# A change to a kernel

A Trainium2 kernel in raw Bass. Each change is traced through the code before it is run; then its result is given, and at the end why.

## The inputs

From the reference program:

~~~python
D_MODEL = 1024
BATCH = 1
SEQ = 1024
DEPTH = 2
DEC_BATCH = 1
DEC_SEQ = 32
PAST_LEN = 512
CHUNK = 64
N_A_LAYERS = DEPTH // 2
N_B_LAYERS = DEPTH - N_A_LAYERS
HEAD_DIM = 128
N_HEADS_A = D_MODEL // HEAD_DIM
N_KV_A = 2
GROUP_A = N_HEADS_A // N_KV_A
D_ATT = N_HEADS_A * HEAD_DIM
N_IDX_HEADS = 8
IDX_DIM = 64
TOPK_MAX = 256
IDX_SCALE = (N_IDX_HEADS * IDX_DIM) ** -0.5
N_HEADS_B = D_MODEL // HEAD_DIM
D_ATT_B = N_HEADS_B * HEAD_DIM
D_FF = 4 * D_MODEL
BLOCK_Q = 128
ALPHA = (2.0 * DEPTH) ** 0.25
BETA = (8.0 * DEPTH) ** -0.25
LN_EPS = 1e-5
FORGET_BIAS_INIT = 2.0
A_IN = D_ATT + 2 * N_KV_A * HEAD_DIM + N_IDX_HEADS * IDX_DIM + IDX_DIM + N_IDX_HEADS
A_SPLITS = (D_ATT,
            D_ATT + N_KV_A * HEAD_DIM,
            D_ATT + 2 * N_KV_A * HEAD_DIM,
            D_ATT + 2 * N_KV_A * HEAD_DIM + N_IDX_HEADS * IDX_DIM,
            D_ATT + 2 * N_KV_A * HEAD_DIM + N_IDX_HEADS * IDX_DIM + IDX_DIM)
B_KV_IN = 2 * D_ATT_B + N_HEADS_B
def setup_inputs(seed: int = 0) -> dict:
    key = jax.random.key(seed)
    ks = jax.random.split(key, 20)
    def nrm(k, shape, s):
        return jax.random.normal(k, shape, jnp.float32) * s
    v0, v1 = A_SPLITS[1], A_SPLITS[2]
    a_col_scale = jnp.ones((A_IN,), jnp.float32).at[v0:v1].set(BETA)
    b_col_scale = jnp.concatenate([jnp.ones((D_ATT_B,), jnp.float32),
                                   jnp.full((D_ATT_B,), BETA, jnp.float32),
                                   jnp.full((N_HEADS_B,), 0.5, jnp.float32)])
    inputs = {}
    inputs['x_prompt'] = nrm(ks[0], (BATCH, SEQ, D_MODEL), 1.0)
    inputs['x_sample'] = nrm(ks[1], (DEC_BATCH, DEC_SEQ, D_MODEL), 1.0)
    inputs['cache_a_k'] = nrm(ks[2], (N_A_LAYERS, DEC_BATCH, PAST_LEN, N_KV_A, HEAD_DIM), 1.0)
    inputs['cache_a_v'] = nrm(ks[3], (N_A_LAYERS, DEC_BATCH, PAST_LEN, N_KV_A, HEAD_DIM), BETA)
    inputs['cache_a_kidx'] = nrm(ks[4], (N_A_LAYERS, DEC_BATCH, PAST_LEN, IDX_DIM), 1.0)
    inputs['cache_b_k'] = nrm(ks[5], (DEC_BATCH, PAST_LEN, N_HEADS_B, HEAD_DIM), 1.0)
    inputs['cache_b_v'] = nrm(ks[6], (DEC_BATCH, PAST_LEN, N_HEADS_B, HEAD_DIM), BETA)
    inputs['cache_b_logf'] = jax.nn.log_sigmoid(FORGET_BIAS_INIT + nrm(ks[7], (DEC_BATCH, PAST_LEN, N_HEADS_B), 0.5))
    inputs['w_a_in'] = nrm(ks[8], (N_A_LAYERS, D_MODEL, A_IN), D_MODEL ** -0.5) * a_col_scale
    inputs['w_a_o'] = nrm(ks[9], (N_A_LAYERS, D_ATT, D_MODEL), BETA * D_ATT ** -0.5)
    inputs['w_b_kv'] = nrm(ks[10], (D_MODEL, B_KV_IN), D_MODEL ** -0.5) * b_col_scale
    inputs['b_b_f'] = FORGET_BIAS_INIT + nrm(ks[11], (N_HEADS_B,), 0.5)
    inputs['w_b_q'] = nrm(ks[12], (N_B_LAYERS, D_MODEL, D_ATT_B), D_MODEL ** -0.5)
    inputs['w_b_o'] = nrm(ks[13], (N_B_LAYERS, D_ATT_B, D_MODEL), BETA * D_ATT_B ** -0.5)
    inputs['w_up'] = nrm(ks[14], (DEPTH, D_MODEL, D_FF), D_MODEL ** -0.5)
    inputs['w_down'] = nrm(ks[15], (DEPTH, D_FF, D_MODEL), BETA * D_FF ** -0.5)
    inputs['ln_g'] = 1.0 + nrm(ks[16], (DEPTH, 2, D_MODEL), 0.02)
    inputs['ln_b'] = nrm(ks[17], (DEPTH, 2, D_MODEL), 0.02)
    return inputs
def setup_inputs(seed=0):
    import zlib
    import numpy as np
    out = dict(_drawn_inputs(seed))
    spreads = {}
    factors = {'cache_a_k': 2.667, 'cache_b_k': 3.385, 'cache_b_logf': 8.0}
    for name, (base, spread) in spreads.items():
        noise = np.random.default_rng([zlib.crc32(name.encode()), seed]).standard_normal(out[name].shape)
        drawn = base * np.exp(spread * noise) if base else spread * noise
        out[name] = __import__('jax').numpy.asarray(drawn.astype(out[name].dtype))
    for name, factor in factors.items():
        out[name] = (out[name] * factor).astype(out[name].dtype)
    return out
~~~

## The kernel

This version passes the check below. Parts that the changes do not touch are left out, as marked.

~~~python
from contextlib import ExitStack
import numpy as np
import concourse.bass as bass
from concourse import mybir
F32 = mybir.dt.float32
F32R = mybir.dt.float32r
ALU = mybir.AluOpType
ACT = mybir.ActivationFunctionType
AX_X = mybir.AxisListType.X
P = 128
D = 1024
KT = D // P
SEQ, NEW, PAST = 1024, 32, 512
TOK = SEQ + NEW
TT = SEQ // P + 1
ST = TT - 1
HEADS, HD = 8, 128
# ... lines 18 to 36 left out
def width_of(t):
    return PAST + NEW if t == ST else P * (t + 1)
def key0_of(t):
    return S0 if t == ST else 0
def wait_apart(engine, sem, value, passed):
    engine.wait_ge(sem, value)
    engine.sem_inc(passed, 1)
class Group:
    def __init__(self, tiles, banks):
        self.tiles, self.banks = tiles, banks
# ... lines 47 to 51 left out
    def at(self, t):
# ... lines 53 to 73 left out
class Phase:
# ... lines 75 to 83 left out
    def ps(self, name, shape):
        return self.ctx.enter_context(self.nc.psum_tensor(f"{self.name}_{name}", shape, F32))
# ... lines 86 to 106 left out
def refill(nc, name, ident, grp, xh, xl, source, residual=None, y=None, gain=None, shift=None, keep=None, last=False,
           ahead=None, along=None):
    tiles = grp.tiles
    TN = len(tiles)
    with Phase(nc, name) as ph:
# ... lines 112 to 118 left out
        if norm:
            fed, centred, scaled, shifted = (ph.sem(n) for n in ("fed", "centred", "scaled", "shifted"))
            params, vec, root = ph.sem("params"), ph.sem("vec"), ph.sem("root")
            aggregated, varied, inverted = (ph.sem(n) for n in ("aggregated", "varied", "inverted"))
            up = ph.ps("up", [P, 2, 2, 512])
            summed = ph.sb("summed", [P, 2, D])
            cent = ph.sb("cent", [P, 2, D])
            done = ph.sb("done", [P, 2, D])
# ... lines 127 to 141 left out
        def _(sp):
# ... lines 143 to 147 left out
            if source != "sbuf":
                for t in range(TN):
                    if t >= 2:
                        sp.wait_ge(vec if norm else turned, 1 + 3 * (t - 2) if norm else t - 1)
                    sp.dma_start(rows[:rows_of(tiles[t]), t % 2], residual(tiles[t])).then_inc(rin[t % 2], 16)
# ... lines 153 to 164 left out
        if norm:
            @block.gpsimd
            def _(pool):
                pool.wait_ge(params, 32)
                for t in range(TN):
                    r = rows_of(tiles[t])
                    pool.wait_ge(scaled, t + 1)
# ... lines 172 to 175 left out
                    nc.gpsimd.tensor_tensor(done[:r, t % 2], cent[:r, t % 2], shifts[:r], ALU.add).then_inc(shifted, 1)
                    pool.wait_ge(shifted, t + 1)
                    pool.dma_start(keep(tiles[t]), done[:r, t % 2]).then_inc(kept[t % 2], 16)
# ... lines 179 to 188 left out
        def _(pe):
            def feed(t):
# ... lines 191 to 193 left out
                for j in range(KT):
                    mm = nc.tensor.transpose(up[:r, t % 2, j // 4, j % 4 * P:(j % 4 + 1) * P],
                                             y[:, j, grp.at(tiles[t])], ident[:])
                mm.then_inc(fed, 1)
            def turn(t):
# ... lines 199 to 205 left out
                for j in range(KT):
                    mm = nc.tensor.transpose(back[:, t % 2, j // 4, j % 4 * P:j % 4 * P + r],
                                             src(t)[:r, j * P:(j + 1) * P], ident[:r, :r])
                mm.then_inc(turned, 1)
# ... lines 210 to 224 left out
        def _(act):
# ... lines 226 to 229 left out
            def scale(t):
                r, s = rows_of(tiles[t]), t % 2
                act.wait_ge(centred, t + 1)
                act.wait_ge(inverted, t + 1)
                nc.scalar.mul(cent[:r, s], cent[:r, s], small[:r, s, 2:3]).then_inc(scaled, 1)
            def high_of(t):
                act.wait_ge(turned, t + 1)
                nc.scalar.copy(fm(xh, t), bank(t)).then_inc(high, 1)
# ... lines 238 to 250 left out
        def _(dve):
            def low_of(t):
                dve.wait_ge(high, t + 1)
                nc.vector.tensor_tensor(fm(xl, t), bank(t), fm(xh, t).bitcast(F32), ALU.subtract).then_inc(low, 1)
            for t in range(TN + 3):
# ... lines 256 to 262 left out
                if norm and 1 <= t <= TN:
                    r1, s1 = rows_of(tiles[t - 1]), (t - 1) % 2
                    dve.wait_ge(root, t)
                    nc.vector.reciprocal(small[:r1, s1, 2:3], small[:r1, s1, 1:2]).then_inc(inverted, 1)
# ... lines 267 to 274 left out
                if norm and t < TN:
                    dve.wait_ge(vec, 3 * t + 1)
                    for c in range(2):
                        nc.vector.bn_stats(stats[:r, s, c], summed[:r, s, c * 512:(c + 1) * 512]).then_inc(vec, 1)
# ... lines 279 to 287 left out
class Ring:
# ... lines 289 to 293 left out
        self.full = False
    def fill_from(self, ph, weights, first=0):
# ... lines 296 to 301 left out
    def split_high(self, act, s):
        act.wait_ge(self.first_in, 32)
        self.nc.scalar.copy(self.wh[:, s], self.raw[:, s]).then_inc(self.first_high, 1)
# ... lines 305 to 313 left out
        self.full = False
        return (self.raw, self.wh, self.wl, [ph.sem(f"weights_in{s}") for s in range(2)], ph.sem("weights_high"),
                ph.sem("weights_low"), spared)
def project(nc, name, grp, ring, xh, xl, weights, ident=None, first=0, blocks=KT, last_cols=P, y=None, fm=None, turns=None,
            beside=None, along=None):
    wv = weights.rearrange("(k p) n -> p k n", p=P)
    NB, G = grp.banks, grp.g
    LOOK_AHEAD = 3
    with Phase(nc, name) as ph:
# ... lines 323 to 345 left out
        segments, at, so_far = [], 0, 0
        if beside:
            segments.append((0, beside.blocks, None, 0))
            at = beside.blocks
        for turn0, count, stores in turns or []:
# ... lines 351 to 353 left out
            at, so_far = turn0 + count, so_far + count
# ... lines 355 to 365 left out
        def load(sp, n, s):
            sp.wait_ge(low, n + 1)
            if isinstance(n, int) and n == blocks - 1 and last_cols < P:
                at = (first + n) * P
                sp.dma_start(raw[:, s].rearrange("p (k n) -> p k n", k=KT)[:, :, 0:last_cols],
                             wv[:, :, at:at + last_cols]).then_inc(win[s], 16)
            else:
                sp.dma_start(raw[:, s].rearrange("p (k n) -> p k n", k=KT),
                             wv[:, :, bass.ds((n + first) * P, P)]).then_inc(win[s], 16)
        @block.sync
        def _(sp):
            if spared:
                for s in range(2):
                    sp.sem_inc(win[s], 16)
# ... lines 380 to 415 left out
        def _(pool):
            pool.sem_inc(low, 2 + spared)
            def split_low(n, s):
                pool.wait_ge(high, n + 1)
                nc.gpsimd.tensor_tensor(wl[:, s], raw[:, s], wh[:, s].bitcast(F32), ALU.subtract).then_inc(low, 1)
# ... lines 421 to 432 left out
        def _(pe):
            pe.sem_inc(multiplied, 2)
            if beside:
                beside.begin(pe)
            def multiply(n, s):
# ... lines 438 to 440 left out
                done, every = 0, NB * KT // max(1, len(units))
                for g in range(NB):
                    for k in range(KT):
                        for part, (w, x) in enumerate(((wh, xh), (wh, xl), (wl, xh))):
                            mm = nc.tensor.matmul(acc[:, s, g, 0:G], w[:, s, k * P:(k + 1) * P],
                                                  x[:, k, g * G:(g + 1) * G], start=k == 0 and part == 0,
                                                  stop=k == KT - 1 and part == 2)
                        if k == KT - 1:
                            if g < NB - 1 and y is None:
                                mm.then_inc(group, 1)
                            if g == NB - 1:
                                mm.then_inc(multiplied, 1)
# ... lines 453 to 457 left out
            def turn(n, s, m):
                if beside and isinstance(m, int) and m == 0:
                    beside.end(pe)
                for t in range(TT):
# ... lines 462 to 469 left out
                    mm = nc.tensor.transpose(tb[:r, t // 4 % 2, t % 4 * P:(t % 4 + 1) * P],
                                             stage[:, s, t * P:t * P + r], ident[:])
                    if t in (3, 7, 8):
                        mm.then_inc(turned, 1)
# ... lines 474 to 481 left out
        def split_high(act, n, s):
            act.wait_ge(win[s], n // 2 * 16 + 16 if isinstance(n, int) else (n - s) * 8 + 16)
            act.wait_ge(multiplied, n + 1)
            nc.scalar.copy(wh[:, s], raw[:, s]).then_inc(high, 1)
        def take(engine, copy, n, s, stores, m_less_n):
            engine.wait_ge(stored[s], n // 2 * 32 + 32 if isinstance(n, int) else (n - s) * 16 + 32)
            for g in range(NB):
# ... lines 489 to 492 left out
                copy(stage[:, s, g * G:(g + 1) * G], acc[:, s, g, 0:G]).then_inc(staged if g < NB - 1 else taken, 1)
# ... lines 494 to 502 left out
        def start_stages(engine):
            engine.sem_inc(rowed, 1)
            for s in range(2):
                engine.sem_inc(stored[s], 32)
                engine.sem_inc(tstored[s], 32)
        @block.scalar
        def _(act):
            if not beside:
                if spared:
                    act.sem_inc(high, spared)
                whole_range("scalar", act, spared, blocks - spared, lambda n, s: split_high(act, n, s))
                return
            act.sem_inc(taken, 2)
# ... lines 516 to 527 left out
        def _(dve):
# ... lines 529 to 531 left out
            dve.sem_inc(taken, 2)
# ... lines 533 to 546 left out
class TurnedCaches:
    FROM, EACH, SLOTS = 3, 2, 4
# ... lines 549 to 556 left out
        self.tiles = [ph.sb(f"cache{j}", [P, PAST // P, rows.shape[1] * rows.shape[2]])
                      for j, (rows, _, _) in enumerate(self.jobs)]
        self.stage = ph.sb("stage", [P, self.SLOTS, PAST])
        self.bank = ph.ps("bank", [P, 2, 512])
    def after(self, t):
        if t < self.FROM:
            return ()
        at = (t - self.FROM) * self.EACH
        return range(min(at, len(self.heads)), min(at + self.EACH, len(self.heads)))
    def load(self, sp):
        for j, (rows, _, _) in enumerate(self.jobs):
            sp.dma_start(self.tiles[j][:], rows.rearrange("(t p) h d -> p t (h d)", p=P)).then_inc(self.loaded[j], 16)
    def turn(self, pe, n):
# ... lines 570 to 573 left out
        for t in range(PAST // P):
            mm = self.nc.tensor.transpose(self.bank[:w, n % 2, t * P:(t + 1) * P],
                                          self.tiles[j][:, t, h * w:(h + 1) * w], self.ident[:])
        mm.then_inc(self.turned, 1)
    def take(self, act, n):
# ... lines 579 to 582 left out
        self.nc.scalar.copy(self.stage[:w, n % self.SLOTS], self.bank[:w, n % 2]).then_inc(self.copied, 1)
# ... lines 584 to 590 left out
class Indexer:
    TILES = [2, ST, 3, 4, 5, 6, 7]
# ... lines 593 to 610 left out
    def distance(self, t):
        at = (ST - 1) * P - (PAST if t == ST else t * P)
        return self.minus[:, at:at + width_of(t)]
    def prepare(self, ph, fm, wtok):
# ... lines 615 to 619 left out
        with Phase(nc, "ready") as p:
# ... lines 621 to 631 left out
            def _(sp):
                qrows = fm[A_QI * P:(A_QI + 4) * P].rearrange("(h d) c -> d h c", d=IDX_D)
                krows = fm[A_KI * P:A_KI * P + IDX_D]
                for half in range(2):
                    at = slice(half * 64, half * 64 + 64)
                    sp.dma_start(kraw[at], krows).then_inc(k_in, 16)
                    sp.dma_start(qraw[at, :, 0:QN], qrows[:, :, self.Q0:SEQ]).then_inc(q_in, 16)
                    sp.dma_start(qraw[at, :, QN:QN + NEW], qrows[:, :, SN:KEYS]).then_inc(q_in, 16)
# ... lines 640 to 643 left out
            def _(pool):
# ... lines 645 to 649 left out
                nc.gpsimd.tensor_tensor(kll[:], kraw[:], khh[:].bitcast(F32), ALU.subtract).then_inc(kready, 1)
                pool.wait_ge(kready, 1)
            @block.scalar
            def _(act):
                act.wait_ge(k_in, 32)
                nc.scalar.copy(khh[:], kraw[:]).then_inc(khigh, 1)
# ... lines 656 to 660 left out
                for h in range(IDX_H):
                    if h >= 2:
                        act.wait_ge(qready, h - 1)
                    nc.scalar.copy(qtmp[64:128, h % 2].bitcast(F32R), qraw[64:128, h]).then_inc(qcopied, 1)
                    nc.scalar.copy(qhl[0:64, h, 0:QN + NEW], qraw[0:64, h]).then_inc(qcopied, 1)
                act.wait_ge(qcopied, 2 * IDX_H)
            @block.vector
            def _(dve):
# ... lines 669 to 671 left out
                nc.vector.tensor_scalar(left, minus[:], -1.0, None, ALU.mult).then_inc(measured, 1)
                dve.wait_ge(measured, 2)
                nc.vector.tensor_tensor(minus[:], minus[:], left, ALU.min).then_inc(measured, 1)
                for h in range(IDX_H):
                    dve.wait_ge(qcopied, 2 * h + 1)
                    nc.vector.tensor_tensor(qhl[64:128, h, 0:QN + NEW], qraw[64:128, h], qtmp[64:128, h % 2],
                                            ALU.subtract).then_inc(qready, 1)
                dve.wait_ge(qready, IDX_H)
                dve.wait_ge(measured, 3)
    def mix_into(self, ph):
        self.rel = ph.sb("rel", [P, 2, SEQ])
        self.dots = ph.ps("dots", [P, 2, 512])
# ... lines 684 to 686 left out
    def end(self, pe):
        pe.wait_ge(self.rectified, len(self.list))
    def score(self, pe, n):
        i, t, h = self.list[n]
        wd, k0, q = width_of(t), key0_of(t), self.q_of(t)
        if n >= 1:
            pe.wait_ge(self.rectified, n)
        for a in range(0, wd, 512):
            b = min(a + 512, wd)
            for part, k in enumerate((self.khh, self.kll)):
                mm = self.nc.tensor.matmul(self.dots[:, a // 512, 0:b - a], self.qhl[:, h, q:q + P],
                                           k[:, k0 + a:k0 + b], start=part == 0, stop=part == 1)
        mm.then_inc(self.multiplied, 1)
    def weigh(self, act, n):
        i, t, h = self.list[n]
        rel = self.rel[:, n % 2, 0:width_of(t)]
# ... lines 703 to 705 left out
        self.nc.scalar.activation(rel, self.dots[:].rearrange("p a b -> p (a b)")[:, 0:width_of(t)], ACT.Relu
# ... lines 707 to 709 left out
    def add(self, pool, n):
        i, t, h = self.list[n]
        rel, score = self.rel[:, n % 2, 0:width_of(t)], self.bias[t]
# ... lines 713 to 718 left out
    def choose(self, dve):
        nc, steps = self.nc, self.steps
        for t in (0, 1):
            steps.up(nc.vector.tensor_copy(self.bias[t], self.distance(t)))
            dve.wait_ge(self.step, steps.n)
            steps.up(nc.vector.memset(self.bias[t][0:CHUNK, width_of(t) - CHUNK:width_of(t)], -BIG))
# ... lines 725 to 729 left out
    def choose_tiles(self, dve, which):
        nc, steps, step = self.nc, self.steps, self.step
        tiles = [self.TILES[i] for i in which]
        best = [self.best[:, j] for j in range(len(which))]
        scores = [self.bias[t] for t in tiles]
        rest = [self.left[:, j, 0:width_of(t)] for j, t in enumerate(tiles)]
        rounds = [(TOPK_STREAM if t == ST else TOPK) // 8 - 1 for t in tiles]
# ... lines 737 to 743 left out
        for j, t in enumerate(tiles):
            if t != ST:
                wd = width_of(t)
                seen[j] = steps.up(nc.vector.memset(scores[j][0:CHUNK, wd - CHUNK:wd], BARRED))
        each(every, lambda j: nc.vector.max(best[j], scores[j]))
        each(every, lambda j: nc.vector.match_replace(rest[j], best[j], scores[j], TAKEN))
        def loop(js, count):
            n0, width = steps.n, len(js)
            with dve.Fori(0, count) as r:
                for i, j in enumerate(js):
                    wait_apart(dve, step, r * (2 * width) + n0 + i + 1 - width, self.passed)
                    nc.vector.max(best[j], rest[j]).then_inc(step, 1)
                for i, j in enumerate(js):
                    wait_apart(dve, step, r * (2 * width) + n0 + i + 1, self.passed)
                    nc.vector.match_replace(rest[j], best[j], rest[j], TAKEN).then_inc(step, 1)
            steps.n += 2 * width * count
            for i, j in enumerate(js):
                seen[j] = steps.n - width + i + 1
        both = min(rounds)
# ... lines 763 to 767 left out
        each(every, lambda j: nc.vector.tensor_tensor(rest[j], rest[j], scores[j], ALU.not_equal))
        each(every, lambda j: nc.vector.tensor_scalar(rest[j], rest[j], BIG, -BIG, ALU.mult, ALU.add))
        each(every, lambda j: nc.vector.tensor_tensor(scores[j], rest[j], self.distance(tiles[j]), ALU.add))
        dve.wait_ge(step, steps.n)
class ForgetGates:
    def __init__(self, nc, ident, fm, b_f, cache_logf, out_prompt, out_sample, minus_c, ctok):
        self.nc, self.ident, self.fm, self.b_f, self.cache_logf = nc, ident, fm, b_f, cache_logf
        self.out_prompt, self.out_sample, self.minus_c, self.ctok = out_prompt, out_sample, minus_c, ctok
        self.steps = {("sync", 1): self.load, ("sync", "end"): self.store,
# ... lines 777 to 779 left out
    def mix_into(self, ph):
# ... lines 781 to 788 left out
        self.bank = ph.ps("bank", [P, 2, 512])
        self.fin, self.ready, self.acts, self.summed, self.turned, self.copied, self.kept = (
            ph.sem(n) for n in ("f_in", "ready", "acts", "summed", "turned_gates", "copied", "kept"))
# ... lines 792 to 811 left out
    def then(self, dve, instruction, signal=None):
        self.s.up(instruction)
        dve.wait_ge(self.s.sem, self.s.n)
        if signal is not None:
            dve.sem_inc(signal, 1)
    def before_exp(self, dve):
# ... lines 818 to 822 left out
        then(dve, nc.vector.tensor_scalar(e[:], z[:], -1.0, None, ALU.mult))
        then(dve, nc.vector.tensor_tensor(e[:], e[:], z[:], ALU.max), self.ready)
    def before_ln(self, dve):
# ... lines 826 to 831 left out
        then(dve, nc.vector.tensor_tensor(r[:], r[:], e[:], ALU.mult))
    def sum_up(self, dve):
# ... lines 834 to 837 left out
        then(dve, nc.vector.tensor_tensor(d[:], d[:], e[:], ALU.mult))
        then(dve, nc.vector.tensor_scalar(u[:], u[:], 1.0, None, ALU.is_gt))
        then(dve, nc.vector.tensor_tensor(u[:], u[:], r[:], ALU.mult))
        then(dve, nc.vector.tensor_tensor(u[:], u[:], self.lnu[:], ALU.mult))
        then(dve, nc.vector.tensor_tensor(u[:], u[:], d[:], ALU.add))
        then(dve, nc.vector.tensor_tensor(logf[:], z[:], u[:], ALU.subtract))
        then(dve, nc.vector.tensor_copy(stream[:, PAST:], logf[:, SEQ:TOK]))
        then(dve, nc.vector.tensor_tensor_scan(c[:, 0:SEQ], ones[:], logf[:, 0:SEQ], 0.0, ALU.mult, ALU.add))
        then(dve, nc.vector.tensor_tensor_scan(c[:, S0:KEYS], ones[:, 0:PAST + NEW], stream[:], 0.0, ALU.mult,
                                               ALU.add), self.summed)
        nc.vector.tensor_scalar(self.mc[:], c[:], -1.0, None, ALU.mult).then_inc(self.copied, 1)
    def turn(self, pe):
        nc, bank, ident = self.nc, self.bank, self.ident
        pe.wait_ge(self.summed, 1)
        for n in range(2):
            for t in range(TT):
# ... lines 854 to 856 left out
                mm = nc.tensor.transpose(bank[:r, n, t * HEADS:(t + 1) * HEADS], src, ident[:HEADS, :HEADS])
        mm.then_inc(self.turned, 1)
    def take_rows(self, dve):
        nc, bank = self.nc, self.bank
        dve.wait_ge(self.turned, 1)
        for n, to in enumerate((self.ltok, self.ctok)):
# ... lines 863 to 866 left out
        dve.wait_ge(self.copied, 3)
def attend(nc, name, ident, grp, o, fmq, q0, fmk, v_prompt, v_past, v_new, bias=None, minus_c=None, ctok=None):
    sparse = bias is not None
    QW = (grp.cols + P - 1) // P * P
    VT = KEYS // P + 1
    order = sorted(grp.tiles, key=width_of)
    U = len(order)
# ... lines 874 to 879 stand in the diff
        q_parts.append((grp.at(ST), slice(SN, KEYS)))
    Q, K, V = range(3)
    PREPARING = (5, 6, 8)
    with Phase(nc, name) as ph:
        qraw, kraw, vraw = ph.sb("qraw", [P, grp.cols]), ph.sb("kraw", [P, KEYS]), ph.sb("vraw", [P, VT, HD])
        qh, ql = (ph.sb(n, [P, 2, QW], F32R) for n in ("qh", "ql"))
        kh, kl = (ph.sb(n, [P, 2, KEYS], F32R) for n in ("kh", "kl"))
        vhl = ph.sb("vhl", [P, 2, VT, 2, HD], F32R)
        part_sum = ph.sb("part_sum", [P, 2, HD])
        qscale, slope = ph.sb("qscale", [P, HEADS]), ph.sb("slope", [P, HEADS])
        prob = ph.sb("prob", [P, 2, WIDE])
        pth, ptl = (ph.sb(n, [P, 2, KT, P], F32R) for n in ("pth", "ptl"))
        top, shift = ph.sb("top", [P, 2]), ph.sb("shift", [P, 2])
        total, inverse = ph.sb("total", [P, TS]), ph.sb("inverse", [P, TS])
        if not sparse:
            minus = ph.sb("minus", [P, 2, KEYS])
# ... lines 896 to 902 stand in the diff
        multiplied, biased, row_top, shifted, raised = (
            ph.sem(n) for n in ("multiplied", "biased", "row_top", "shifted", "raised"))
        turned, thigh, tlow, summed, inverted, half_scaled, scaled = (
            ph.sem(n) for n in ("turned", "thigh", "tlow", "summed", "inverted", "half_scaled", "scaled"))
        CONSTANTS = 1 + 2 * (QW > grp.cols) + 2 * HEADS + 3 * (not sparse)
        loads = (16 * len(q_parts), 16, 48)
        def unit(n):
            return n % NU // U, order[n % NU % U]
        def slot(n, pair):
            if not sparse:
                return unit(n)[0]
            if isinstance(pair, int):
                return (pair + n // NU) // 2
# ... lines 916 to 921 stand in the diff
                return []
            jobs = []
            if not (last and s == 1):
                if sparse and i == U - 2:
                    jobs = [(Q, s + 1, 1 - s)]
                elif not sparse and i in PREPARING:
                    jobs = [(PREPARING.index(i), s + 1, 1 - s)]
# ... lines 929 to 931 left out
        def done(engine, sem, unit_no, first, u0):
            if not (first and unit_no < 0):
                engine.wait_ge(sem, u0 + unit_no + 1)
# ... lines 935 to 944 left out
        def _(sp):
            def load(what, head):
                if not (isinstance(head, int) and head == 0):
                    wait_apart(sp, lows[what], head, passed)
                if what == Q:
                    for to, at in q_parts:
                        sp.dma_start(qraw[:, to], fmq[bass.ds(q0 + head * P, P), at]).then_inc(loaded[Q], 16)
                elif what == K:
                    sp.dma_start(kraw[:], fmk[bass.ds(head * P, P)]).then_inc(loaded[K], 16)
                else:
                    cols = bass.ds(head * P, P)
# ... lines 956 to 964 left out
            def body(u0, pair, first, last):
                for s in range(2):
                    if not sparse:
                        if not first:
                            sp.wait_ge(biased, u0 + (s + 1) * U - NU)
                        sp.dma_start(minus[:, s], minus_c[bass.ds(pair * 2 + s, 1)].rearrange("a k -> (a k)")
                                     .partition_broadcast(P)).then_inc(c_in[s], 16)
                    for n in range(s * U, (s + 1) * U):
                        for what, ahead, _ in prepared(n, first, last):
# ... lines 974 to 976 left out
        def _(pool):
# ... lines 978 to 991 left out
            def low(what, head, s):
                pool.wait_ge(highs[what], head + 1)
                to, raw, high = ((ql[:, s, 0:grp.cols], qraw, qh[:, s, 0:grp.cols]), (kl[:, s], kraw, kh[:, s]),
                                 (vhl[:, s, :, 1], vraw, vhl[:, s, :, 0]))[what]
                nc.gpsimd.tensor_tensor(to, raw[:], high.bitcast(F32), ALU.subtract).then_inc(lows[what], 1)
            for what in (Q, K, V):
                low(what, 0, 0)
            def body(u0, pair, first, last):
                for n in range(NU):
                    for what, ahead, s in prepared(n, first, last):
# ... lines 1002 to 1004 left out
        def _(pe):
            pe.wait_ge(constants, CONSTANTS)
            def scores(n, u0, pair, first):
                s, t = unit(n)
# ... lines 1009 to 1015 left out
                done(pe, biased, n - 2, first, u0)
                wd, k0, q = width_of(t), key0_of(t), slice(grp.start[t], grp.start[t] + P)
                ks = slot(n, pair)
                for a in range(0, wd, 512):
                    b = min(a + 512, wd)
                    to = logits[:, n % 2, a // 512, 0:b - a]
                    parts = ((qh, kh), (ql, kh), (qh, kl))
                    masked = not sparse and b == wd
                    for i, (x, y) in enumerate(parts):
                        mm = nc.tensor.matmul(to, x[:, s, q], part(y, ks)[:, k0 + a:k0 + b], start=i == 0,
                                              stop=i == 2 and not masked)
                    if masked:
                        m = rows_of(t)
                        mm = nc.tensor.matmul(logits[:, n % 2, a // 512, b - a - m:b - a], one[:], later[:, 0:m],
                                              start=False, stop=True)
                mm.then_inc(multiplied, 1)
            def turn(n, u0, first):
# ... lines 1033 to 1042 stand in the diff
                s, t = unit(n)
                wd, v0 = width_of(t), key0_of(t) // P
                if not sparse and n % U == 0:
                    pe.wait_ge(lows[V], (pair * 2 + s if n >= 0 else pair * 2 - 2 + s) + 1)
                elif sparse and n == 0:
                    pe.wait_ge(lows[V], 1 if isinstance(pair, int) and pair < 2 else
                               2 if isinstance(pair, int) else pair)
                done(pe, tlow, n, first, u0)
                done(pe, scaled, n - 2, first, u0)
# ... lines 1052 to 1062 stand in the diff
                    if n < NU:
                        scores(n, u0, pair, first)
                    if not (first and n < 3):
                        weigh(n - 3, u0, pair, first)
                    if n <= NU and not (first and n < 1):
                        turn(n - 1, u0, first)
            pairs(pe, body)
        @block.scalar
        def _(act):
            def high(what, head, s):
                act.wait_ge(loaded[what], head * loads[what] + loads[what])
                if what == Q:
                    nc.scalar.mul(qraw[:], qraw[:], qscale[:, bass.ds(head, 1)]).then_inc(qscaled, 1)
                    act.wait_ge(qscaled, head + 1)
                    nc.scalar.copy(qh[:, s, 0:grp.cols], qraw[:]).then_inc(highs[Q], 1)
                elif what == K:
                    nc.scalar.copy(kh[:, s], kraw[:]).then_inc(highs[K], 1)
                else:
                    nc.scalar.copy(vhl[:, s, :, 0], vraw[:]).then_inc(highs[V], 1)
            def raise_(n, u0, pair, first):
                s, t = unit(n)
                wd = width_of(t)
                done_apart(act, shifted, n, first, u0)
                scale = slope[:, bass.ds((pair if n >= 0 else pair - 1) * 2 + s, 1)] if sparse else 1.0
                nc.scalar.activation(prob[:, n % 2, 0:wd], prob[:, n % 2, 0:wd], ACT.Exp, scale=scale,
                                     bias=shift[:, n % 2:n % 2 + 1], accum_out=total[:, n % TS:n % TS + 1]
                                     ).then_inc(raised, 1)
            def turned_high(n, u0, first):
                s, t = unit(n)
# ... lines 1092 to 1104 stand in the diff
                high(what, 0, 0)
            def body(u0, pair, first, last):
                for n in range(NU + 2 if last else NU):
                    if not (first and n < 2):
                        turned_high(n - 2, u0, first)
                    if n <= NU and not (first and n < 1):
                        raise_(n - 1, u0, pair, first)
                    for what, ahead, s in prepared(n, first, last):
# ... lines 1113 to 1115 left out
        def _(dve):
            def add_bias(n, u0, pair, first):
                s, t = unit(n)
                wd, k0, b2 = width_of(t), key0_of(t), n % 2
# ... lines 1120 to 1123 left out
                add = bias[t] if sparse else minus[:, s, k0:k0 + wd]
                nc.vector.tensor_tensor_reduce(out=prob[:, b2, 0:wd],
                                               in0=logits[:, b2].rearrange("p a b -> p (a b)")[:, 0:wd], in1=add,
                                               scale=1.0, scalar=-3.0e38, op0=ALU.add, op1=ALU.max,
                                               accum_out=top[:, b2:b2 + 1]).then_inc(biased, 1)
            def negate(n, u0, pair, first):
                s, t = unit(n)
                b2 = n % 2
                dve.wait_ge(biased, u0 + n + 1)
                if sparse:
                    nc.vector.tensor_scalar(shift[:, b2:b2 + 1], top[:, b2:b2 + 1],
                                            slope[:, bass.ds(pair * 2 + s, 1)], -1.0, ALU.mult, ALU.mult
                                            ).then_inc(shifted, 1)
                else:
                    row = ctok[:, t, bass.ds(pair * 2 + s, 1)]
                    nc.vector.tensor_scalar(row_c[:, b2:b2 + 1], top[:, b2:b2 + 1], row, None, ALU.add
                                            ).then_inc(row_top, 1)
            def less_row(n, u0, pair, first):
                s, t = unit(n)
                b2 = n % 2
                row = ctok[:, t, bass.ds(pair * 2 + s, 1)]
                dve.wait_ge(row_top, u0 + n + 1)
                nc.vector.tensor_scalar(shift[:, b2:b2 + 1], row_c[:, b2:b2 + 1], -1.0, row, ALU.mult, ALU.add
                                        ).then_inc(shifted, 1)
            def turned_low(n, u0, first):
# ... lines 1149 to 1169 stand in the diff
                                        None, ALU.mult).then_inc(half_scaled, 1)
# ... lines 1171 to 1176 stand in the diff
                                               op0=ALU.mult, op1=ALU.add).then_inc(scaled, 1)
            def body(u0, pair, first, last):
                for n in range(NU + 4 if last else NU):
                    if not (first and n < 4):
                        invert(n - 4, u0, first)
                    if n < NU + 2 and not (first and n < 2):
# ... lines 1183 to 1194 left out
def mlp(nc, name, grp, ring, xh, xl, y, w_up, w_down, beside=None):
    UP, LOADS, BLOCKS, CHUNKS = 4, 8, 12, D_FF // 512
    NB, G = grp.banks, grp.g
    wu = w_up.rearrange("(k p) n -> p k n", p=P)
    wd = w_down.rearrange("(k p) n -> p k n", p=P)
    frees = {UP + 2 * (load - UP) + 1 if load >= UP else load: load + 2 for load in range(LOADS)}
    with Phase(nc, name) as ph:
# ... lines 1202 to 1204 left out
        acc = ph.ps("acc", [P, 2, NB, 512])
# ... lines 1206 to 1220 left out
        def _(sp):
            if spared:
                for s in range(2):
                    sp.sem_inc(win[s], 16)
            def load(c, n):
                sp.wait_ge(low, c * LOADS + n + 1)
                if n % LOADS < UP:
                    src, k = wu[:, :, bass.ds((c + n // LOADS) * 512 + n % LOADS * P, P)], KT
                else:
                    src, k = wd[:, bass.ds(c * 4, 4), (n - UP) * 256:(n - UP + 1) * 256], 4
                sp.dma_start(raw[:, n % 2].rearrange("p (k n) -> p k n", k=k), src).then_inc(win[n % 2], 16)
            loads(sp, load)
        def split_high(act, c, n):
            act.wait_ge(win[n % 2], c * (LOADS * 8) + n // 2 * 16 + 16)
            done = n - 1 if 2 <= n <= 5 else UP + 2 * (n - 5) if n > 5 else (-2, 0)[n]
            act.wait_ge(multiplied, c * BLOCKS + done + 3)
            nc.scalar.copy(wh[:, n % 2], raw[:, n % 2]).then_inc(high, 1)
        def split_low(pool, c, n):
            pool.wait_ge(high, c * LOADS + n + 1)
            nc.gpsimd.tensor_tensor(wl[:, n % 2], raw[:, n % 2], wh[:, n % 2].bitcast(F32), ALU.subtract
                                    ).then_inc(low, 1)
        def look_ahead(engine, split_one, after_block):
            for n in range(spared, 2):
                split_one(engine, 0, n)
            def body(c, last=False):
                for n in range(BLOCKS):
                    if n in frees and not (last and frees[n] >= LOADS):
# ... lines 1248 to 1251 left out
            body(CHUNKS - 1, last=True)
# ... lines 1253 to 1255 left out
        def _(act):
            if spared:
                act.sem_inc(high, spared)
# ... lines 1259 to 1261 left out
            act.sem_inc(taken, 2)
            def take(c, n):
# ... lines 1264 to 1266 left out
                if n < UP:
# ... lines 1268 to 1271 left out
                    nc.scalar.copy(hh[:, n], h).then_inc(squared, 1)
                else:
                    nc.scalar.copy(per_block(h), banks).then_inc(taken, 1)
            look_ahead(act, split_high, take)
        @block.gpsimd
        def _(pool):
            pool.sem_inc(low, 2 + spared)
# ... lines 1279 to 1281 left out
            pool.sem_inc(step, 2)
            nc.gpsimd.memset(y[:, 0:KT, :], 0.0).then_inc(cleared, 1)
            pool.wait_ge(cleared, 1)
            def finish(c, n):
                h = hidden[:, n % 2]
                if n < UP:
                    pool.wait_ge(squared, c * (UP * 2) + 2 * n + 2)
                    nc.gpsimd.tensor_tensor(hl[:, n], h, hh[:, n].bitcast(F32), ALU.subtract).then_inc(split, 1)
                    pool.wait_ge(split, c * UP + n + 1)
                    pool.sem_inc(step, 1)
# ... lines 1292 to 1297 left out
        def _(pe):
            pe.sem_inc(multiplied, 3)
            def multiply(n, ks):
                up = n < UP
                load = n if up else UP + (n - UP) // 2
                last = (KT if up else 4) - 1
                for k in ks:
                    for g in range(NB):
                        at = k * P if up else k * 256 + n % 2 * P
                        w_h, w_l = (w[:, load % 2, at:at + P] for w in (wh, wl))
                        x_h, x_l = (x[:, k, g * G:(g + 1) * G] for x in ((xh, xl) if up else (hh, hl)))
                        for part, (w, x) in enumerate(((w_h, x_h), (w_h, x_l), (w_l, x_h))):
                            mm = nc.tensor.matmul(acc[:, n % 2, g, 0:G], w, x, start=k == 0 and part == 0,
                                                  stop=k == last and part == 2)
                if ks[-1] == last:
                    mm.then_inc(multiplied, 1)
# ... lines 1314 to 1335 left out
        def _(dve):
# ... lines 1337 to 1339 left out
            dve.sem_inc(taken, 2)
            nc.vector.memset(y[:, 0:KT, :], 0.0).then_inc(cleared, 1)
            dve.wait_ge(cleared, 1)
            def body(c):
                for n in range(BLOCKS):
                    dve.wait_ge(multiplied, c * BLOCKS + n + 4)
                    banks = acc[:, n % 2, :, 0:G]
                    if n < UP:
# ... lines 1348 to 1350 left out
                        nc.vector.tensor_tensor(h, h, h, ALU.mult).then_inc(squared, 1)
# ... lines 1352 to 1354 left out
                        nc.vector.tensor_tensor(hl[:, n], h, hh[:, n].bitcast(F32), ALU.subtract).then_inc(split, 1)
                    else:
                        at = per_block(y[:, n - UP])
                        nc.vector.tensor_tensor(at, banks, at, ALU.add).then_inc(taken, 1)
            chunks(dve, body)
            dve.wait_ge(taken, CHUNKS * BLOCKS + 2)
def trunk(nc, x_prompt, x_sample, cache_a_k, cache_a_v, cache_a_kidx, cache_b_k, cache_b_v, cache_b_logf, w_a_in,
# ... lines 1362 to 1379 left out
    def to_rows(prompt, stream, block):
        at = bass.ds(block * P, P)
        return [(prompt[:, at].rearrange("(t p) n -> p t n", p=P), lambda st: st[:, 0:ST]),
                (stream[:, at], lambda st: st[:NEW, ST])]
# ... lines 1384 to 1398 left out
    def after_attention(layer, name, grp, rows, y, w_o, before, between, after, beside=None):
        with Phase(nc, f"{name}_x") as p:
# ... lines 1401 to 1407 left out
            refill(nc, f"{name}_norm2", ident, grp, xh, xl, "norm", residual=between, y=y, gain=ln_g[layer, 1],
                   shift=ln_b[layer, 1], keep=after, last=True)
# ... lines 1410 to 1479 left out
~~~

## The check

Each version is built for the chip and then run in the instruction-level simulator with its race detector on. The run must end, and the outputs must be finite and agree with the reference within bounds. A version can fail by a data race, a semaphore race, a deadlock, NaN or inf, wrong values, a read of memory that it has not written, or a refusal by the build. The simulator fills memory that was never written with NaN and refuses most reads of bytes that still belong to an earlier tile. The race detector takes semaphore waits and drains, with what follows from them, as order. Queue order serves between TensorE's matmuls and transposes, except in the row-tile case below; on another engine it does not order a compute instruction's write after an earlier compute instruction's read, whatever the distance. It also counts as data races, when nothing orders them, two engines on one PSUM bank and 32-partition quadrant, reads included; two matmuls from different row tiles of one tiling mode into one bank and quadrant; and two Pool instructions in which different Q7 cores both read or both write the same 16 partitions, the cores being counted from each operand's start partition. A wait on an engine's compute instruction covers its earlier compute instructions. Most reads of SBUF or PSUM bytes last written under another tensor's name are refused, padding included.

## Change 1, to the kernel above

~~~diff
--- before.py
+++ after.py
@@ -874,6 +874,8 @@
     NU = 2 * U
     TS = 6
     WIDE = max(width_of(t) for t in order)
+    wide = lambda t: width_of(t) > 512
+    both_halves = wide
     prompt = [t for t in grp.tiles if t != ST]
     q_parts = [(slice(0, len(prompt) * P), slice(prompt[0] * P, (prompt[-1] + 1) * P))]
     if ST in grp.tiles:
@@ -896,7 +898,8 @@
             row_c = ph.sb("row_c", [P, 2])
             later = ph.sb("later", [P, P], F32R)
             one = ph.sb("one", [P, P], F32R)
-        logits, trans, outs = ph.ps("logits", [P, 2, 2, 512]), ph.ps("trans", [P, 2, 512]), ph.ps("outs", [P, 2, 512])
+        logits, outs = ph.ps("logits", [P, 2, 2, 512]), ph.ps("outs", [P, 2, 512])
+        trans = ph.ps("trans", [P, 8, P])
         loaded, highs, lows = ([ph.sem(f"{kind}_{x}") for x in "qkv"] for kind in ("loaded", "highs", "lows"))
         c_in = [ph.sem(f"c_in{s}") for s in range(2)]
         constants, qscaled, passed = (ph.sem(n) for n in ("constants", "qscaled", "passed"))
@@ -916,6 +919,8 @@
             return 0 if n < 0 else bass.ds(pair - 1, 1)
         def part(x, at):
             return x[:, at] if isinstance(at, int) else x[:, at].rearrange("p a b -> p (a b)")
+        def turned_at(n):
+            return 0 if wide(unit(n)[1]) or n % 2 == 0 else 4
         def prepared(n, first, last):
             s, i = n // U, n % U
             if n >= NU:
@@ -1033,10 +1038,11 @@
                 s, t = unit(n)
                 wd = width_of(t)
                 done(pe, raised, n, first, u0)
-                done(pe, tlow, n - 1, first, u0)
+                overlap = wide(t) or wide(unit(n - 1)[1])
+                done(pe, tlow, n - 1 if overlap else n - 2, first, u0)
                 for j, a in enumerate(range(0, wd, P)):
                     b = min(a + P, wd)
-                    mm = nc.tensor.transpose(trans[:b - a, j // 4, j % 4 * P:(j % 4 + 1) * P],
+                    mm = nc.tensor.transpose(trans[:b - a, turned_at(n) + j],
                                              prob[:, n % 2, a:b], ident[:])
                 mm.then_inc(turned, 1)
             def weigh(n, u0, pair, first):
@@ -1052,11 +1058,14 @@
                 vs = slot(n, pair)
                 tiles = [(j, min(P, wd - j * P)) for j in range((wd + P - 1) // P)]
                 for j, m in tiles:
-                    v = vhl[:m, vs, v0 + j]
+                    v, end = vhl[:m, vs, v0 + j], j == len(tiles) - 1
                     v = v.rearrange("p h d -> p (h d)" if isinstance(vs, int) else "p a h d -> p (a h d)")
-                    nc.tensor.matmul(outs[:, n % 2, 0:2 * HD], pth[:m, n % 2, j], v, start=j == 0, stop=False)
-                    mm = nc.tensor.matmul(outs[:, n % 2, 0:HD], ptl[:m, n % 2, j], v[:, 0:HD], start=False,
-                                          stop=j == len(tiles) - 1)
+                    if both_halves(t):
+                        nc.tensor.matmul(outs[:, n % 2, 0:2 * HD], pth[:m, n % 2, j], v, start=j == 0, stop=False)
+                    else:
+                        nc.tensor.matmul(outs[:, n % 2, 0:HD], pth[:m, n % 2, j], v[:, 0:HD], start=j == 0, stop=False)
+                        nc.tensor.matmul(outs[:, n % 2, 0:HD], pth[:m, n % 2, j], v[:, HD:], start=False, stop=False)
+                    mm = nc.tensor.matmul(outs[:, n % 2, 0:HD], ptl[:m, n % 2, j], v[:, 0:HD], start=False, stop=end)
                 mm.then_inc(summed, 1)
             def body(u0, pair, first, last):
                 for n in range(NU + 3 if last else NU):
@@ -1092,13 +1101,10 @@
                 wd = width_of(t)
                 done(act, turned, n, first, u0)
                 done(act, summed, n - 2, first, u0)
-                full, rest = wd // P, wd % P
-                for i, a in enumerate(range(0, full, 4)):
-                    b = min(a + 4, full)
-                    last = nc.scalar.copy(pth[:, n % 2, a:b].rearrange("p a n -> p (a n)"),
-                                          trans[:, a // 4, 0:(b - a) * P])
+                full, rest, at = wd // P, wd % P, turned_at(n)
+                last = nc.scalar.copy(pth[:, n % 2, 0:full], trans[:, at:at + full])
                 if rest:
-                    last = nc.scalar.copy(pth[:rest, n % 2, full], trans[:rest, full // 4, 0:P])
+                    last = nc.scalar.copy(pth[:rest, n % 2, full], trans[:rest, at + full])
                 last.then_inc(thigh, 1)
             act.wait_ge(constants, CONSTANTS)
             for what in (Q, K, V):
@@ -1149,21 +1155,20 @@
                 s, t = unit(n)
                 wd = width_of(t)
                 done(dve, thigh, n, first, u0)
-                full, rest = wd // P, wd % P
-                for a in range(0, full, 4):
-                    b = min(a + 4, full)
-                    last = nc.vector.tensor_tensor(ptl[:, n % 2, a:b].rearrange("p a n -> p (a n)"),
-                                                   trans[:, a // 4, 0:(b - a) * P],
-                                                   pth[:, n % 2, a:b].rearrange("p a n -> p (a n)").bitcast(F32),
-                                                   ALU.subtract)
+                full, rest, at = wd // P, wd % P, turned_at(n)
+                last = nc.vector.tensor_tensor(ptl[:, n % 2, 0:full], trans[:, at:at + full],
+                                               pth[:, n % 2, 0:full].bitcast(F32), ALU.subtract)
                 if rest:
-                    last = nc.vector.tensor_tensor(ptl[:rest, n % 2, full], trans[:rest, full // 4, 0:P],
+                    last = nc.vector.tensor_tensor(ptl[:rest, n % 2, full], trans[:rest, at + full],
                                                    pth[:rest, n % 2, full].bitcast(F32), ALU.subtract)
                 last.then_inc(tlow, 1)
             def invert(n, u0, first):
                 done(dve, raised, n, first, u0)
                 nc.vector.reciprocal(inverse[:, n % TS:n % TS + 1], total[:, n % TS:n % TS + 1]).then_inc(inverted, 1)
             def normalise(n, u0, first):
+                if not both_halves(unit(n)[1]):
+                    dve.sem_inc(half_scaled, 1)
+                    return
                 done(dve, summed, n, first, u0)
                 done(dve, inverted, n, first, u0)
                 nc.vector.tensor_scalar(part_sum[:, n % 2], outs[:, n % 2, HD:2 * HD], inverse[:, n % TS:n % TS + 1],
@@ -1171,6 +1176,12 @@
             def normalise_rest(n, u0, pair, first):
                 s, t = unit(n)
                 head = (pair if n >= 0 else pair - 1) * 2 + s
+                if not both_halves(t):
+                    done(dve, summed, n, first, u0)
+                    done(dve, inverted, n, first, u0)
+                    nc.vector.tensor_scalar(o[:, t, bass.ds(head * HD, HD)], outs[:, n % 2, 0:HD],
+                                            inverse[:, n % TS:n % TS + 1], None, ALU.mult).then_inc(scaled, 1)
+                    return
                 done(dve, half_scaled, n, first, u0)
                 nc.vector.scalar_tensor_tensor(out=o[:, t, bass.ds(head * HD, HD)], in0=outs[:, n % 2, 0:HD],
                                                scalar=inverse[:, n % TS:n % TS + 1], in1=part_sum[:, n % 2],
~~~

### Trace

1. Hunks in order.
 - `wide`/`both_halves`: true for tiles of width over 512.
 - PSUM: `trans` goes from [P, 2, 512] to [P, 8, P], and is declared after `outs`.
 - `turned_at(n)`: first slot of `trans`, 0 or 4.
 - PE `turn`: waits for `tlow` of n-1 or n-2; new output index.
 - PE `weigh`: narrow tiles sum all three products in `outs[:, n % 2, 0:HD]`.
 - ACT `turned_high` and DVE `turned_low`: one instruction over `full` slots, plus the rest.
 - DVE `normalise`: for narrow tiles only `sem_inc(half_scaled, 1)`.
 - DVE `normalise_rest`: for narrow tiles waits `summed` and `inverted`, then a `tensor_scalar` into `o`.

2. PSUM layout. `logits` is 2·2·512·4 = 8 KiB, `outs` 4 KiB, `trans` 8·128·4 = 4 KiB: 4+2+2 = 8 banks, as before. Slots 0–3 of `trans` are 2048 bytes, one bank; slots 4–7 are the other.

3. Slot ranges. A prompt tile t has width 128(t+1), so t = 0..3 are narrow with 1 to 4 slots. At `at` = 4 and t = 3 the range is 4:8, the end of the tensor. Tiles 4..7 use 0:5 to 0:8. ST has width 512+32 = 544, hence wide: full = 4, rest = 32, slot 4, partitions 0–31. `turn` writes `trans[:32, 4]` and both readers read just `trans[:rest, at + full]`. Every slot read was written by the transposes of that unit, under the same name.

4. Does parity survive the pair boundary? NU = 2U is even. `turn(-1)` in a later body is unit NU-1 of the earlier one; Python gives -1 % 2 = 1 and (NU-1) % 2 = 1. `unit(-1)` reduces modulo NU to the same tile. `unit(n - 1)` for n = -1 becomes unit NU-2, the right predecessor. For n = 0 in the first body, `unit(-1)` may be wide, but `done` skips a negative unit when `first`, and nothing precedes it.

5. Can PE write a bank of `trans` that another engine still reads?
 - Narrow n after narrow n-1: the banks differ by parity. The occupant of the same bank is n-2, or something older, and the wait is for `tlow` n-2. `turned_low(n-2)` waits `thigh` n-2, so the ACT reader is covered too.
 - Narrow n after wide n-1: `overlap` is true, wait on n-1.
 - Wide n: wait on n-1, which covers everything earlier.
 - Wide n-2, narrow n-1, narrow n: n-1 waited on n-2, and n waits on n-2 as well.
 
 ACT and DVE on one bank: while DVE runs `turned_low(n-1)`, ACT may run `turned_high(n)` only once `turned` n has fired; both narrow means different banks, otherwise n had to wait for `tlow` n-1. No two engines meet in one bank.

6. What else relied on the old n-1 wait? `pth[:, n % 2]` is rewritten by ACT after `summed` n-2; `weigh(n-2)` waited `tlow` n-2, so both readers of the old `pth` are done. `ptl[:, n % 2]` is rewritten after `thigh` n, which lies behind that same `summed` n-2. `prob[:, n % 2]` is read by PE and its release goes by the turn itself; the lines in `add_bias` that wait are left out and unchanged. The weaker wait on narrow units adds no cycle.

7. Operands of the merged copies. `pth[:, n % 2, 0:full]` is [P, full, 128] and `trans[:, at:at + full]` has the same shape, on dense data. `tensor_tensor` has one PSUM input and one SBUF input, within the limit of one PSUM tensor. The ST copy comes before the rest copy on the same engine, and the increment sits on the later one.

8. `weigh` by hand, t = 1 with two slots: j = 0, `start=True`, pth·v_high; then pth·v_low with start False into the same columns; then ptl·v_high. j = 1 repeats with start False; `end` is true on the last ptl matmul. PSUM rules in the Trainium skill: the first matmul clears bits for bank × quadrants and sets its columns, later ones accumulate. The sum is the old left half plus the old right half. `v` is [m, 256] in both rearranges, so `v[:, HD:]` is the low part. A wide unit later in that bank starts with `start=True` over 256 columns, so stale columns HD: do no harm. The narrow DVE path reads 0:HD only.

9. Does the sequencer's `sem_inc(half_scaled, 1)` race with the engine's increment? Wide `normalise_rest(n)` waits for u0+n+1. Each unit contributes one increment, so counts hold. The danger is a narrow unit's increment overtaking a wide one's still in flight and satisfying its wait. The call lines of the body are left out in part; the printed ones bound it: the last body runs `range(NU + 4)` and `invert(n - 4)` has lag 4, the greatest lag possible. `normalise` of a wide unit waits on `inverted` of that unit, so its lag cannot be less than 4 without stalling on a later instruction of its own queue. `normalise` and `normalise_rest` are thus in one iteration. The wide wait then stands in DVE's queue before the next unit's `sem_inc`, and earlier `sem_inc`s precede the wide instruction. That wait is met by its own increment alone.

10. Narrow `normalise_rest`: waits `summed` n (all matmuls of the group) and `inverted` n (the reciprocal), so both reads follow their writers. Skipping `normalise` removes its `summed` and `inverted` waits, but they reappear here. `scaled` fires once per unit on completion, and PE's `done(scaled, n - 2)` still protects `outs[:, n % 2]`. The destination slice of `o` and the pointer scalar match the wide path; ST never takes this path.

11. Reuse of `inverse[:, n % 6]` and `part_sum`. `invert(n)` waits `raised` n; that lies behind `multiplied` n, and PE issues `scores(n)` after `weigh(n-4)`, which waited `scaled` n-6. The read of n-6 therefore precedes the write. `part_sum[:, n % 2]`, written after `summed` n, lies behind `scaled` n-2 likewise. Both chains hold with narrow units mixed in, since `scaled` is kept for each.

12. Forecast. The riskiest new access is the transposes of a narrow unit going ahead while the previous unit's `trans` is read; `done(pe, tlow, n - 1 if overlap else n - 2, first, u0)` with the bank chosen by parity closes it. Second is the sequencer increment of `half_scaled`, closed by the order within one iteration, which depends partly on unprinted call lines. No fault is found, so the version should pass.

Verdict before the run: it passes the check (chance of passing: 88 in 100).

### Result

The version passed the check.

## Why change 1 passed

A near version failed with a data race:

~~~text
PsumBankConflict: PSUM bank conflict (core 0): DVE READ(early_heads_outs) and the earlier PE WRITE(early_heads_outs) both use PSUM bank 4, partitions 0-31, and nothing orders them: the earlier instruction is PE instruction #1610 and engine DVE is only synchronized with PE instructions through #1604.
Prior Instruction I-3090 :  PE Matmult out=[dt.float32@early_heads_outs_set+256:[[512, 128], [1, 128]]] in=[dt.float32r@early_heads_vhl_set+256:[[6656, 128], [1, 128]], dt.float32r@early_heads_ptl_set+1152:[[2048, 128], [1, 128]]] start_tensor_calc=False stop_tensor_calc=True tile_size=(128, 128) tile_position=(0, 0)  update:S[early_heads_summed]++1
[cut]
~~~

From that version to this one:

~~~diff
--- before.py
+++ after.py
@@ -875,7 +875,6 @@
     TS = 6
     WIDE = max(width_of(t) for t in order)
-    TURNED = 12
-    tiles_of = lambda t: (width_of(t) + P - 1) // P
-    both_halves = lambda t: width_of(t) > 512
+    wide = lambda t: width_of(t) > 512
+    both_halves = wide
     prompt = [t for t in grp.tiles if t != ST]
     q_parts = [(slice(0, len(prompt) * P), slice(prompt[0] * P, (prompt[-1] + 1) * P))]
@@ -900,6 +899,6 @@
             later = ph.sb("later", [P, P], F32R)
             one = ph.sb("one", [P, P], F32R)
-        logits, outs = ph.ps("logits", [P, 2, 2, 512]), ph.ps("outs", [P, 2, 2 * HD])
-        trans = ph.ps("trans", [P, TURNED, P])
+        logits, outs = ph.ps("logits", [P, 2, 2, 512]), ph.ps("outs", [P, 2, 512])
+        trans = ph.ps("trans", [P, 8, P])
         loaded, highs, lows = ([ph.sem(f"{kind}_{x}") for x in "qkv"] for kind in ("loaded", "highs", "lows"))
         c_in = [ph.sem(f"c_in{s}") for s in range(2)]
@@ -922,5 +921,5 @@
             return x[:, at] if isinstance(at, int) else x[:, at].rearrange("p a b -> p (a b)")
         def turned_at(n):
-            return 0 if n % 2 == 0 else TURNED - tiles_of(unit(n)[1])
+            return 0 if wide(unit(n)[1]) or n % 2 == 0 else 4
         def prepared(n, first, last):
             s, i = n // U, n % U
@@ -1040,5 +1039,5 @@
                 wd = width_of(t)
                 done(pe, raised, n, first, u0)
-                overlap = tiles_of(t) + tiles_of(unit(n - 1)[1]) > TURNED
+                overlap = wide(t) or wide(unit(n - 1)[1])
                 done(pe, tlow, n - 1 if overlap else n - 2, first, u0)
                 for j, a in enumerate(range(0, wd, P)):
@@ -1063,5 +1062,5 @@
                     v = v.rearrange("p h d -> p (h d)" if isinstance(vs, int) else "p a h d -> p (a h d)")
                     if both_halves(t):
-                        nc.tensor.matmul(outs[:, n % 2], pth[:m, n % 2, j], v, start=j == 0, stop=False)
+                        nc.tensor.matmul(outs[:, n % 2, 0:2 * HD], pth[:m, n % 2, j], v, start=j == 0, stop=False)
                     else:
                         nc.tensor.matmul(outs[:, n % 2, 0:HD], pth[:m, n % 2, j], v[:, 0:HD], start=j == 0, stop=False)
~~~

The place where it could most easily have broken is the two-unit use of `outs`. `outs` is `[P, 2, 512]`, 2048 bytes per parity, so units of opposite parity sit in different PSUM banks. DVE may then read `outs[:, n % 2]` while PE already sums the next unit; `done(pe, scaled, n - 2, first, u0)` guards only the same parity.

The near version declared `ph.ps("outs", [P, 2, 2 * HD])`: 2·256·4 = 2048 bytes, both parities in one bank. Its message names a DVE read and a PE write of `early_heads_outs` in bank 4. The PE operand starts at +256, which is parity 1. Its `ptl` operand at +1152 = 1024 + 128 is slot 1 with stop set, so it ends a two-slot unit of 2·3 = 6 matmuls. DVE was ordered only through #1604, six before #1610: likely it was reading parity 0, the unit before. The part of the message shown here, which is cut, does not print the DVE operand.

The deciding rule, from the message and the PSUM page, is that two engines on one bank and quadrant need an order even for disjoint columns. The page reports this collision on trn2 itself; this near version on a chip is not run.

The trace in hindsight. The decision rested on steps 5 and 10, with step 2's sizes. Step 5 works through banks by parity for `trans` only. Step 10 protects `outs[:, n % 2]` through `done(scaled, n - 2)`, which covers reuse of the same parity; that the other parity lies in another bank follows from step 2's 4 KiB for `outs` but is not said, and that is where the near version failed. Step 9 rested partly on unprinted call lines in DVE's body; the pass settles its doubt about `half_scaled` for the simulator. Step 6 leaves the unprinted waits in `add_bias` unchecked.

To carry over. When a double-buffered PSUM tensor is declared or resized, check that each half starts its own 2 KiB bank if one engine reads one half while another writes the other; a wait on unit n-2 does not order access to the neighbouring half.
